# A change to a kernel

A Trainium2 kernel in raw Bass. Each change is traced through the code before it is run; then its result is given, and at the end why.

## The inputs

From the reference program:

~~~python
D_MODEL = 1024
BATCH = 1
SEQ = 256
DEPTH = 2
HEAD_DIM = 64
N_HEADS = D_MODEL // HEAD_DIM
N_HEADS_A = N_HEADS // 4
N_HEADS_B = N_HEADS // 4
N_HEADS_C = N_HEADS - N_HEADS_A - N_HEADS_B
WIDTH_A = N_HEADS_A * HEAD_DIM
WIDTH_B = N_HEADS_B * HEAD_DIM
WIDTH_C = N_HEADS_C * HEAD_DIM
DIFF_DIM = HEAD_DIM // 2
ROPE_THETA = 500000.0
ROPE_FRACTION = 4
Q_BLOCK = 128
MOBA_BLOCK = 256
MOBA_TOPK = 3
MOBA_Q_CHUNK = 32
DILATED_PATTERNS = ((128, 1), (512, 4), (2048, 16))
SW_BLOCK = 128
D_FF = ((8 * D_MODEL // 3 + 255) // 256) * 256
CONV_WIDTH = 3
EPS = 1e-6
NEG_INF = -1e30
DEPTH_2 = 1
SSM_WIDTH = D_MODEL // 2
SSM_GROUP = 16
SSM_GROUPS = SSM_WIDTH // SSM_GROUP
SSM_STATE = 64
DT_MIN = 1e-3
DT_MAX = 1e-1
ATTN_HEADS = 8
ATTN_KV_HEADS = 2
ATTN_WIDTH = ATTN_HEADS * HEAD_DIM
IDX_HEADS = 8
IDX_DIM = 32
TOPK_MAX = 256
ROPE_THETA_2 = 10000.0
NEG_BIG = -1e30
PEER_HEADS = 8
PEER_KEYS = 128
PEER_EXPERTS = PEER_KEYS * PEER_KEYS
PEER_KEY_DIM = 128
PEER_TOPK = 16
def setup_inputs(seed=0):
    out = dict(first_inputs(seed))
    for name, value in second_inputs(seed + 1).items():
        if name != "x":
            out[name + "_2"] = value
    return out
def setup_inputs(seed=0):
    import zlib
    import numpy as np
    out = dict(_drawn_inputs(seed))
    spreads = {}
    factors = {'a_re_2': 200.0,
     'norm_f_g_2': 22.961,
     'a_im_2': 32.4,
     'log_dt_2': 34.992,
     'b_re_2': 35.432,
     'b_im_2': 35.992,
     'c_re_2': 38.952,
     'c_im_2': 38.976}
    for name, (base, spread) in spreads.items():
        noise = np.random.default_rng([zlib.crc32(name.encode()), seed]).standard_normal(out[name].shape)
        drawn = base * np.exp(spread * noise) if base else spread * noise
        out[name] = __import__('jax').numpy.asarray(drawn.astype(out[name].dtype))
    for name, factor in factors.items():
        out[name] = (out[name] * factor).astype(out[name].dtype)
    return out
~~~

## The kernel

This version passes the check below. Parts that the changes do not touch are left out, as marked.

~~~python
import math
from contextlib import ExitStack
import numpy as np
import concourse.bass as bass
from concourse import mybir
F32 = mybir.dt.float32
F32R = mybir.dt.float32r
I32 = mybir.dt.int32
U32 = mybir.dt.uint32
BF16 = mybir.dt.bfloat16
ALU = mybir.AluOpType
ACTF = mybir.ActivationFunctionType
# ... lines 13 to 38 left out
    def up(self, *events):
        self.n += self.step
        for ev in events:
            self.values[ev] = self.n
        return self.sem
class Engine:
    def __init__(self, e, counting):
        self.e, self.counting, self.met = e, counting, {}
    def wait_ge(self, signal, *events):
        if not events:
            value = signal.n
        elif self.counting:
            value = 0
        else:
            value = max(signal.values[ev] for ev in events)
        if value > self.met.get(signal.name, 0):
            self.met[signal.name] = value
            self.e.wait_ge(signal.sem, value)
class Count:
    def then_inc(self, sem, n):
        return self
# ... lines 60 to 62 left out
    tensor_tensor = tensor_scalar = scalar_tensor_tensor = tensor_copy = tensor_reduce = op
    tensor_tensor_scan = tensor_tensor_reduce = copy_predicated = reciprocal = op
    max = max_index = match_replace = op
# ... lines 66 to 72 stand in the diff
            return where.enter_context(nc.sbuf_tensor(name, [128, n], dt))
        gcol_s = scoped(ctx, "gcol", 96)
        xs = scoped(ctx, "xs", 2048)
        ids = scoped(ctx, "ids", 128)
# ... lines 77 to 92 left out
        mix = scoped(sc_l, "mix", 2048)[:, :].rearrange("p (t d) -> p t d", t=2)
        att = scoped(sc_l, "att", 3072)[:, :]
        headtmp = scoped(sc_l, "headtmp", 512)[:, :]
# ... lines 96 to 121 left out
        banks = [ctx.enter_context(nc.psum_tensor(f"bank{i}", [128, 512], F32)) for i in range(8)]
        def signal(name, step=1):
            return Signal(ctx.enter_context(nc.semaphore(name)), name, step)
# ... lines 125 to 133 stand in the diff
            first[name] = len(plan)
            plan.extend(units)
        def quarters(w, split=True):
            return [(w[:, h * 1024:h * 1024 + 1024], 1024, split) for h in range(w.shape[1] // 1024)]
        WOUT = [(0, 0), (0, 1), (1, 0), (1, 1), (0, 2), (1, 2), (0, 3), (1, 3)]
        for L in range(DEPTH):
# ... lines 140 to 146 stand in the diff
        stage(("row", "n", 2), [(rows_d[5], 1024, False)])
        FILL = ["qqqq", "uqq", "qqk", "ugg", "ggg", "ugg", "ggg", "gg"]
        kinds = "u" + "".join(FILL) + "gggg"
        left = {"u": [(wu_d[n], 1024, False) for n in range(4)], "q": quarters(wqkv_d[0], False) + quarters(wqkv_d[1], False),
                "k": [(wqk_d, 320, False)], "g": sum([quarters(wga_d[n], False) for n in range(4)], [])}
        of_kind = {a: [len(plan) + i for i, b in enumerate(kinds) if b == a] for a in left}
        stage("wu", [left[a].pop(0) for a in kinds])
# ... lines 154 to 166 left out
        held, halves_of, before, halved = [], [], {}, {}
# ... lines 168 to 240 left out
        def sml(c, n):
            return sml_s[:, c:c + n]
# ... lines 243 to 248 stand in the diff
        maskC = con(K_MC, 512).rearrange("p (t k) -> p t k", t=2)
        maskD = con(K_MD, 512).rearrange("p (t k) -> p t k", t=2)
        pos_i = stat(2).bitcast(I32)
        neghalf = stat(8)
        ss, ms, rstd, rstg, sqg = stat(4), stat(2), stat(2), stat(2), stat(2)
# ... lines 254 to 256 left out
        ang, ra, rb, rn = stat(24), stat(24), stat(24), stat(24)
# ... lines 258 to 269 left out
        m8 = stat(8)
        convs = [sml(S_CONV + 176 * L, 176).rearrange("p (n j) -> p n j", j=4) for L in range(DEPTH)]
# ... lines 272 to 277 stand in the diff
        view = [qkv[:, :, 768 * g:768 * g + 512].rearrange("p t (u d) -> p t u d", d=32 if g == DIFF else 64) for g in range(4)]
        out_bank = {DIFF: (4, 7), DIL0: (4, 4), DIL1: (7, 7), CAUSAL: (4, 4)}
# ... lines 280 to 363 left out
        def RT(n):
# ... lines 365 to 368 left out
        S = RT(4096).rearrange("p (t n c) -> p t n c", t=2, n=16)
# ... lines 370 to 373 left out
        pos = RT(128).bitcast(U32).rearrange("p (h k) -> p h k", h=8)
# ... lines 375 to 393 left out
        bank_of = {}
        def ps(*item):
            return banks[bank_of[item]][:, :]
# ... lines 397 to 400 left out
        def quad(bank, n=4):
# ... lines 402 to 409 left out
        def sp(q):
            q.e.dma_start(x[:, 1, :], x_d[:, 1, :]).then_inc(x1_in.up("x"), 16)
# ... lines 412 to 419 left out
            q.e.dma_start(out_d[tcols(0), :], xg[:, 0, :]).then_inc(out_sent.up("first"), 16)
            q.wait_ge(dve_out, ("fin", 1))
            q.e.dma_start(out_d[tcols(1), out_half[0]], xg[:, 1, out_half[0]]).then_inc(out_sent.up("second"), 16)
            q.wait_ge(out_sent, "first", "second", "last")
        def pe(p):
            emptied = [None] * 8
            turn = [0]
# ... lines 427 to 429 left out
            def claim(b):
                if emptied[b]:
                    p.wait_ge(emptied[b][0], *emptied[b][1:])
# ... lines 433 to 449 left out
            def turned(st, src, ncol, ts, after, of=range(8)):
                for t in ts:
                    for k0, n in parts(st, 0, ncol // 4):
                        b = rot(of)
                        claim(b)
                        p.wait_ge(*after(t, k0 // 4))
                        for k in range(n):
                            m = p.e.transpose(banks[b][:, k * 128:k * 128 + 128], src[:, t, (k0 + k) * 128:(k0 + k + 1) * 128], ids[:, :])
# ... lines 458 to 463 stand in the diff
                        b = rot()
                        claim(b)
                        p.wait_ge(dve_out, ("nrm", st, t))
                        for k in range(4):
                            m = p.e.transpose(banks[b][:, k * 128:k * 128 + 128], src[:, t, (4 * q + k) * 128:(4 * q + k + 1) * 128], ids[:, :])
                        m.then_inc(pe_out.up(("T", st, t, q)), 1)
                        bank_of["T", st, t, q] = b
# ... lines 471 to 522 left out
            def ready_tokens(st):
                return lambda t, k: p.wait_ge(dve_out, ("hT", st, t, part_of(st, k)))
            def whole_at(st, t, q):
                p.wait_ge(dve_out if q else act_out, ("hT", st, t, q))
            def ready_whole(st):
                return lambda t, k: whole_at(st, t, k // 4)
            def ready_whole_both(st):
# ... lines 530 to 535 stand in the diff
                    claim(score_bank(i))
                    ready(i)
                for i in pair:
# ... lines 539 to 541 left out
                    emptied[b] = (dve_out, ("msk", tag, i))
# ... lines 543 to 564 left out
            def kept_streaming(n, b):
                claim(b)
                for k in range(n):
                    p.e.transpose(banks[b][:, 128 * (k % 4):128 * (k % 4) + 128], ids[:, :], ids[:, :])
            p.wait_ge(id_in, "id")
            turned(("n", 0), mix, 8, (0, 1), lambda t, q: (dve_out, ("nrm", ("n", 0), t, q)))
            for L in range(DEPTH):
# ... lines 572 to 575 left out
                def v_ready(i):
                    n = (1, 2, 4, 5)[maps1[i][8]]
                    p.wait_ge(dve_out, ("ev", "win", L, n, 0))
                    p.wait_ge(act_out, ("ev", "win", L, n, 1))
                def qk_turned(js, of=(0, 1)):
                    for j in js:
                        b = rot(of)
                        claim(b)
                        p.wait_ge(pool_out if j // 4 else dve_out, ("rope", L, j // 4))
# ... lines 585 to 590 left out
                def out_turned(g, of):
                    b = rot(of)
                    claim(b)
                    p.wait_ge(dve_out, ("mix", L, g))
# ... lines 595 to 627 left out
                def out_unit(j, halves, between=()):
                    n, h = WOUT[j]
                    i = first["wout", L] + j
                    for t in halves:
                        if t == 0:
                            unit(i)
                        b = (5, 6, 7, 1)[2 * n + t]
                        if h == 0:
                            claim(b)
                        m = mm3(banks[b][:, :], [hT(("n",), 2 * h + k, tcols(t)) for k in range(2)], [unit_pair(i, k, 2, slice(0, 512)) for k in range(2)], h == 0, h == 3,
                                lambda k: p.wait_ge(dve_out, ("mT", L, h)))
                        if h == 3:
                            bank_of[("wout", L), n, t] = b
                            emptied[b] = (dve_out, ("xa", L, t, n))
                            m.then_inc(pe_out.up(("mm", ("wout", L), n, t), ("used", i) if t else None), 1)
                        elif t:
                            m.then_inc(pe_out.up(("used", i)), 1)
                        if t == 0:
                            for c in between:
                                att_steps_of(c)
# ... lines 648 to 658 left out
                for j in range(6):
# ... lines 660 to 669 left out
                            out_turned(g, (0, 1))
                    if j == 5:
# ... lines 672 to 692 stand in the diff
                acc = [[rot() for _ in range(2)] for _ in range(2)]
                for f, t in down_order:
                    i = first["wdown", L] + f
                    if t == 0:
                        unit(i)
                    for n in range(2):
# ... lines 699 to 701 left out
                        p.wait_ge(pool_out, ("y", L, f))
# ... lines 703 to 760 left out
            def state_out(m):
# ... lines 762 to 766 left out
                p.wait_ge(pool_out, ("prod", 2 * m + 1))
# ... lines 768 to 775 left out
            def queries_turned(j):
# ... lines 777 to 782 left out
                elif j == 6:
                    p.wait_ge(pool_out, "ropeI")
# ... lines 785 to 838 left out
            up = by_tokens("wsu", range(first["wsu"], n_units), 2, 512, 2, 2, 0, lambda t, k: p.wait_ge(dve_out, ("glu", k // 2)), lambda n, t: (dve_out, ("gs", n, t)), of=(6, 7), whole=gt2)
            def attention_up(t, n):
                b = 2 * t + n
                for h in range(2):
# ... lines 843 to 847 left out
                    p.wait_ge(act_out, ("hT", "ya", t))
# ... lines 849 to 858 left out
            def ya_turned(t):
# ... lines 860 to 864 left out
                m.then_inc(pe_out.up(("T", "ya", t)), 1)
# ... lines 866 to 972 left out
        def act(a):
            def load(out, src, sig, ev):
                a.e.dma_start(out, src).then_inc(sig.up(ev), 16)
            at = [0]
            def stream(i):
                stream_up_to(until[i])
            def stream_up_to(last):
                while at[0] <= last:
                    u = at[0]
                    at[0] += 1
                    if plan[u][2]:
# ... lines 984 to 986 left out
                        a.e.activation(high_of(u), raw_of(u), ACTF.Copy).then_inc(act_hi.up(("hi", u)), 1)
            def do(out, src, f, ev, **kw):
                a.e.activation(out, src, f, **kw).then_inc(act_out.up(ev), 1)
            def squares(st, t, src, spare, n, *after):
                a.wait_ge(*after)
# ... lines 992 to 994 left out
            def stream_to_norm(st, first_u, row, buf, ev):
                for h in range(4):
# ... lines 997 to 1000 left out
                    if h == 3:
                        half_squares(st, 1, buf, 1, dve_out, ev + (1, 1))
                        turned(st, (0,), 2)
                    stream(first_u + h)
                stream(row)
                turned(st, (1,), 2)
            def turned(st, ts, nq):
                for t in ts:
# ... lines 1009 to 1014 stand in the diff
                if held_by(maps, i) is not None:
                    a.wait_ge(pe_out, ("eT", tag, held_by(maps, i) // 2 * 2))
                do(buf[:, 1024 + 256 * (i % NB):1024 + 256 * (i % NB) + 128 * nk], buf[:, 256 * (i % NB):256 * (i % NB) + 128 * nk], ACTF.Exp, ("ex", tag, i),
                   bias=mx[:, i:i + 1], scale=-1.0, accum_out=den[:, den_of(maps, i):den_of(maps, i) + 1])
            def weights_copied(tag, maps, buf, c):
                if pair_of(maps, c) and c // 2 % 2:
                    a.wait_ge(pe_out, ("eT", tag, c))
# ... lines 1022 to 1027 stand in the diff
            stream_up_to(first["win", 0])
            load(con_s[:, 0:K_W - 128], consts_d[:, 128:K_W], con_in, "con")
            load(sml(0, S_W), smalls_d, sml_in, "sml")
            turned(("n", 0), (0, ), 2)
            stream_up_to(first["win", 0] + 1)
            turned(("n", 0), (1, ), 2)
            stream(0)
            for L in range(DEPTH):
# ... lines 1036 to 1052 left out
                for k in range(24):
                    if k == 0 and L:
                        turned(("n", 1), (1,), 2)
                    if k % 4 == 3:
                        a.wait_ge(pe_out, ("mm", ("win", L), k // 4, 1))
                        do(qkv[:, 1, k // 4 * 512:k // 4 * 512 + 512], ps(("win", L), k // 4, 1), ACTF.Copy, ("ev", "win", L, k // 4, 1))
                    qk_turned(QK_TURNS[L].get(k, ()))
                    stream(first["win", L] + k)
                    if k == 0 and L == 0:
                        a.wait_ge(dve_out, "ra")
                        do(sinP, ra, ACTF.Sin, "sinP")
                        a.wait_ge(dve_out, "rb")
# ... lines 1065 to 1070 left out
                    if k == STATES[0] - 1 and L == 0:
                        a.wait_ge(sml_in, "sml")
# ... lines 1073 to 1078 left out
                for j in range(6):
# ... lines 1080 to 1092 left out
                    if j == 5:
                        for g in OUT_TURNS[5]:
# ... lines 1095 to 1109 stand in the diff
                def y_high(f):
                    a.wait_ge(pool_out, ("ym", L, f))
                    do(yTh[:, f, :], cb[f % 4][0], ACTF.Copy, ("yh", L, f))
                if L == 0:
                    do(sn, t16[0], ACTF.Sin, "sn")
                    do(sh, t16[0], ACTF.Sin, "sh", scale=0.5)
                    do(cn, t16[2], ACTF.Sin, "cn")
                for f in range(NTILE):
                    stream(first["wup", L] + 2 * f)
                    stream(first["wup", L] + 2 * f + 1)
                    if f >= 4:
# ... lines 1121 to 1131 stand in the diff
                for f, t in down_order:
                    if f == NTILE - 1 and L:
                        squares("g", t, x[:, t, :], hn2[:, t, :], 0, dve_out, ("xd", L, t, 1))
                        a.wait_ge(act_out, ("sq", "g", t, 0))
                        squares("g", t, mix[:, t, :], hn2[:, t, :], 1, dve_out, ("xg", t))
# ... lines 1137 to 1146 left out
            a.wait_ge(pe_out, ("used", first["wdown", 1] + NTILE - 1))
            a.e.dma_start(ssb[:, 0:1024], wsm_d[:, 0:1024]).then_inc(wsb_in.up("wsb"), 16)
            a.e.dma_start(cw, wsm_d[:, 1024:2048]).then_inc(wsc_in.up("wsc"), 16)
            for t in range(2):
                a.wait_ge(pe_out, ("T", ("n", 2), t, 0))
                do(hTw[:, 0:4, tcols(t)], quad(ps("T", ("n", 2), t, 0)), ACTF.Copy, ("hT", ("n", 2), t, 0))
# ... lines 1153 to 1160 left out
            def queries():
                for n in range(2):
                    for h in range(4):
                        if h == 3:
                            for t in range(2):
                                a.wait_ge(pe_out, ("mm", "wqkv", n, t))
                                do(proj[:, t, n * 512:(n + 1) * 512], ps("wqkv", n, t), ACTF.Copy, ("ev", "wqkv", n, t))
                        yield
            def index_queries():
                for t in range(2):
                    a.wait_ge(pe_out, ("mm", "wqk", 0, t))
                    do(proj[:, t, 1024:1064], ps("wqk", 0, t)[:, 0:40], ACTF.Copy, ("ev", "wqk", 0, t))
# ... lines 1173 to 1186 left out
            def index_scores(i):
                t, h = idx_of[i]
                a.wait_ge(pe_out, ("idx", i))
                a.wait_ge(pool_out, ("prod", N_REL))
                do(rel[t][:, h:8:4, :], ps("idx", i)[:, 0:256 * t + 256].rearrange("p (s k) -> p s k", s=2), ACTF.Relu, ("rel", i))
            fill = {"q": queries(), "k": index_queries(), "g": gates_projected()}
            for m, f in [(m, f) for m in range(8) for f in range(len(FILL[m]))]:
                if (m, f) == (N_ROPE + 1, 1):
                    a.wait_ge(pool_out, "ropeI")
# ... lines 1196 to 1198 left out
                    a.wait_ge(pool_out, "ropeK")
# ... lines 1200 to 1214 left out
            def ya_turned(t):
                a.wait_ge(pe_out, ("T", "ya", t))
                do(hTw[:, 0:4, tcols(t)], quad(banks[4 + t]), ACTF.Copy, ("hT", "ya", t))
            for c in range(0, 20, 2):
# ... lines 1219 to 1224 left out
                if c == C_GLU:
                    for t in range(2):
                        a.wait_ge(act_out, ("ev", "wga", 3, t))
# ... lines 1228 to 1244 left out
            a.wait_ge(dve_out, ("nrm", ("f", 2), 1, 1))
            a.e.dma_start(spill_d, xs[:, :]).then_inc(spilled.up("spill"), 16)
# ... lines 1247 to 1254 left out
                    do(S[:, t, n:n + 4, :], quad(ps("S", t, n)), ACTF.Copy, ("S", t, n))
# ... lines 1256 to 1282 left out
            for j in range(128):
# ... lines 1284 to 1287 left out
                if j == 4:
                    a.wait_ge(spilled, "spill")
                    a.wait_ge(dve_out, ("G", N_GR - 1))
                    a.e.dma_start(xs[:, :], spill_d).then_inc(back_in.up("back"), 16)
# ... lines 1292 to 1299 left out
            a.wait_ge(pool_out, ("rs", "o", 1))
            do(xg[:, 1, out_half[1]], xg[:, 1, out_half[1]], ACTF.Identity, ("fin", 1), scale=rstd[:, 1:2])
            a.wait_ge(act_out, ("fin", 1))
            a.e.dma_start(out_d[tcols(1), out_half[1]], xg[:, 1, out_half[1]]).then_inc(out_sent.up("last"), 16)
        def dve(v):
            at = [0]
            def stream(i):
                stream_up_to(until[i])
            def stream_up_to(last):
                while at[0] <= last:
                    u = at[0]
                    at[0] += 1
                    if plan[u][2] and lower[u] == "d":
                        v.wait_ge(act_hi, ("hi", u))
                        v.e.tensor_tensor(low_of(u), raw_of(u), high_of(u).bitcast(F32), ALU.subtract).then_inc(dve_lo.up(("lo", u)), 1)
            def tt(out, a, b, op, ev=None, alone=False):
                if not alone:
                    v.wait_ge(dve_out)
                v.e.tensor_tensor(out, a, b, op).then_inc(dve_out.up(ev), 1)
# ... lines 1319 to 1327 left out
            def copy(out, a, ev=None, alone=False):
                if not alone:
                    v.wait_ge(dve_out)
                v.e.tensor_copy(out, a).then_inc(dve_out.up(ev), 1)
# ... lines 1332 to 1337 left out
            def mean(st, t, halves=True):
                v.wait_ge(act_out, ("sq", st, t, 1 if halves else 0))
                if halves:
# ... lines 1341 to 1357 stand in the diff
                        halves_low(st, k, n, tcols(t), quad(ps("T", st, t, k), n), ("hTh", st, t, k), ("hT", st, t, k))
            def reduced(out, src, tmp, quarter, ev):
                ts(tmp, src, 1.0 / TWO_PI, quarter, ALU.mult, ALU.add)
                ts(tmp, tmp, MAGIC, None, ALU.add, None)
                ts(tmp, tmp, MAGIC, None, ALU.subtract, None)
# ... lines 1363 to 1369 left out
            def opening():
                v.wait_ge(pos_in, "pos")
                v.wait_ge(con_in, "con")
# ... lines 1373 to 1378 left out
                v.wait_ge(sml_in, "sml")
# ... lines 1380 to 1465 left out
            def masked(tag, maps, buf, i):
                nk, mask, scale, b = maps[i][0], maps[i][4], maps[i][5], score_bank(i)
# ... lines 1468 to 1479 left out
            def to_norm(st, tag, first_u, row, buf, ev):
                def added(n, t):
                    v.wait_ge(pe_out, ("mm", tag, n, t))
                    add_to_x(n, t, ps(tag, n, t), ev + (t, n))
# ... lines 1484 to 1508 left out
            for L in range(DEPTH):
                spare = [mix[:, t, c:c + 128] for t in range(2) for c in (768, 896)]
                def difference(t):
# ... lines 1512 to 1528 left out
                    v.wait_ge(pool_out, ("rs", DIFF, L, t))
# ... lines 1530 to 1567 left out
                def added(t, n):
                    v.wait_ge(pe_out, ("mm", ("wout", L), n, t))
                    add_to_x(n, t, ps(("wout", L), n, t), ("xa", L, t, n))
                for k in range(24):
                    if k == 0 and L:
                        turned(("n", 1), (1,), 2)
                        v.wait_ge(pe_out, ("mm", ("win", L), 0, 0))
                        copy(qkv[:, 0, 0:512], ps(("win", L), 0, 0), ("ev", "win", L, 0, 0), alone=True)
                    elif k == 0 or k % 4 == 3 and k > 3:
                        v.wait_ge(pe_out, ("mm", ("win", L), k // 4, 0))
                        copy(qkv[:, 0, k // 4 * 512:k // 4 * 512 + 512], ps(("win", L), k // 4, 0), ("ev", "win", L, k // 4, 0), alone=True)
# ... lines 1579 to 1584 left out
                    if k == 3:
                        v.wait_ge(act_out, "cosP", ("ev", "win", L, 0, 1))
# ... lines 1587 to 1589 left out
                for j in range(6):
# ... lines 1591 to 1602 left out
                        att_step(c)
                    if j == 5:
# ... lines 1605 to 1633 stand in the diff
                        next(constants_, None)
                tables = phase_tables(L)
                for f, t in down_order:
# ... lines 1637 to 1640 left out
                    if f == NTILE - 1:
# ... lines 1642 to 1644 left out
                        if L:
# ... lines 1646 to 1651 left out
                            v.wait_ge(pool_out, ("rs", "g", t))
# ... lines 1653 to 1655 left out
                            v.wait_ge(pool_out, ("rs", ("n", 2), t))
# ... lines 1657 to 1659 left out
                            v.e.scalar_tensor_tensor(hn2[:, t, :], mix[:, t, :], sqg[:, t:t + 1], raw_of(row2), ALU.mult, ALU.mult
                                                     ).then_inc(dve_out.up(("nrm", ("n", 2), t), ("used", row2) if t else None), 1)
# ... lines 1662 to 1670 left out
            for t in range(2):
                v.wait_ge(pe_out, ("T", ("n", 2), t, 1))
                copy(hTw[:, 4:8, tcols(t)], quad(ps("T", ("n", 2), t, 1)), ("hT", ("n", 2), t, 1), alone=True)
            krb = kr.unsqueeze(2).broadcast_to([128, 16, 32])
            kib = ki.unsqueeze(2).broadcast_to([128, 16, 32])
            v.wait_ge(wsb_in, "wsb")
# ... lines 1677 to 1682 left out
            v.wait_ge(wsc_in, "wsc")
# ... lines 1684 to 1724 left out
            def scanned(n):
                if n:
                    v.wait_ge(pool_out, ("prod", n - 1))
# ... lines 1728 to 1732 left out
            for n in range(16):
                products_summed(n)
                scanned(n)
                if n == 2 * N_ROPE + 1:
                    cosA = con(K_CA, 64).rearrange("p (t f) -> p t f", t=2)
                    sinA = con(K_SA, 64).rearrange("p (t f) -> p t f", t=2)
                    v.wait_ge(act_out, ("ev", "wqkv", 1, 1))
# ... lines 1740 to 1799 left out
                    copy(S[:, t, n:n + 4, :], quad(ps("S", t, n)), ("S", t, n), alone=True)
# ... lines 1801 to 1846 left out
            def sel_turned(t):
                bank = banks[2 + t]
                v.wait_ge(pe_out, ("sel", t))
                v.wait_ge(spilled, "spill")
# ... lines 1851 to 1903 left out
            v.wait_ge(back_in, "back")
            v.wait_ge(slot_in[slot[first["row", "o"]]], ("raw", first["row", "o"]))
            row = raw_of(first["row", "o"])
            for t in range(2):
                for n in range(2):
                    half = out_half[n]
# ... lines 1910 to 1915 left out
            v.wait_ge(pool_out, ("rs", "o", 0))
            ts(xg[:, 0, :], xg[:, 0, :], rstd[:, 0:1], None, ALU.mult, None, ("fin", 0))
            v.wait_ge(pool_out, ("rs", "o", 1))
            ts(xg[:, 1, out_half[0]], xg[:, 1, out_half[0]], rstd[:, 1:2], None, ALU.mult, None, ("fin", 1))
        def pool(g):
            at = [0]
            def stream(i):
                while at[0] <= until[i]:
                    u = at[0]
                    at[0] += 1
                    if plan[u][2] and lower[u] == "p":
                        g.wait_ge(act_hi, ("hi", u))
                        g.e.tensor_tensor(low_of(u), raw_of(u), high_of(u).bitcast(F32), ALU.subtract).then_inc(pool_lo.up(("lo", u)), 1)
            def tt(out, a, b, op, ev=None, alone=False):
                if not alone:
                    g.wait_ge(pool_out)
                g.e.tensor_tensor(out, a, b, op).then_inc(pool_out.up(ev), 1)
# ... lines 1933 to 1935 left out
            def stream_to_norm(st, first_u, row):
                root(st, 0)
                g.wait_ge(dve_out, ("nrm", st, 0, 1))
                stream(first_u)
                root(st, 1)
                g.wait_ge(dve_out, ("nrm", st, 1, 1))
# ... lines 1942 to 1958 left out
            g.e.memset(neghalf, -0.5).then_inc(pool_out.up("neghalf"), 1)
            for t in range(2):
                root(("n", 0), t)
            g.wait_ge(dve_out, ("nrm", ("n", 0), 1, 1))
            stream(0)
            for L in range(DEPTH):
# ... lines 1965 to 1968 left out
                for k in range(24):
                    if k < 23:
                        stream(first["win", L] + k)
                    if k in ROPES and ROPES[k] != DIFF:
                        g.wait_ge(dve_out, ("ev", "win", L, k // 4, 0), ("rope", L, DIFF))
                        g.wait_ge(act_out, "cosP", ("ev", "win", L, k // 4, 1))
                        rope(view[ROPES[k]], 8, cosp[:, :, 4:12], sinp[:, :, 4:12], spare, ("rope", L, ROPES[k]))
                    if k == 23:
                        stream(first["win", L] + k)
                    if k in (15, 19):
# ... lines 1979 to 1990 stand in the diff
                for f in range(NTILE):
                    stream(first["wup", L] + 2 * f)
                    stream(first["wup", L] + 2 * f + 1)
                    g.wait_ge(act_out, ("silu", L, f))
                    g.wait_ge(dve_out, ("conv", L, f, 1))
                    tt(cb[f % 4][0], cb[f % 4][2], cb[f % 4][1], ALU.mult, ("ym", L, f))
# ... lines 1997 to 1999 left out
                for f, t in down_order:
                    if f == NTILE - 1:
                        if L:
                            root("g", t)
                            root(("n", 2), t)
                            g.wait_ge(dve_out, ("nrm", ("n", 2), t))
                        else:
                            root(("n", 1), t)
                            g.wait_ge(dve_out, ("nrm", ("n", 1), t, 1))
# ... lines 2009 to 2012 left out
            for n in range(16):
# ... lines 2014 to 2020 left out
                if n == 2 * N_ROPE + 1:
                    cosI = con(K_CI, 32).rearrange("p (t f) -> p t f", t=2)
                    sinI = con(K_SI, 32).rearrange("p (t f) -> p t f", t=2)
                    g.wait_ge(act_out, ("ev", "wqk", 0, 1))
# ... lines 2025 to 2027 left out
                    g.wait_ge(act_out, ("ev", "wqkv", 1, 1))
# ... lines 2029 to 2050 left out
        for engine in (pe, sp, act, dve, pool):
# ... lines 2052 to 2083 left out
        for dim, kc, ks in ((64, K_CA, K_SA), (32, K_CI, K_SI)):
# ... lines 2085 to 2097 left out
def feat(v):
    return v.reshape(-1, 128).T
def layout(i):
# ... lines 2101 to 2106 left out
    for l in range(DEPTH):
        cv = np.stack([feat(np.asarray(i["conv_w"][l][j])) for j in range(3)] + [feat(np.asarray(i["conv_b"][l]))], axis=2)
        s[:, S_CONV + 176 * l:S_CONV + 176 * l + 176] = cv.reshape(128, 176)
        for j, n in enumerate(("lambda_q1", "lambda_k1", "lambda_q2", "lambda_k2")):
            s[:, S_LAM + 128 * l + 32 * j:S_LAM + 128 * l + 32 * j + 32] = np.asarray(i[n])[l]
        s[:, S_GD + 64 * l:S_GD + 64 * l + 64] = np.asarray(i["g_diff"])[l]
    s[:, S_DSK:S_DSK + 4] = feat(np.asarray(i["d_skip_2"])[0])
    s[:, S_LDT:S_LDT + 16] = np.repeat(np.asarray(i["log_dt_2"])[0].reshape(16, 2), 64, axis=1).T
# ... lines 2115 to 2120 stand in the diff
    rows = np.concatenate([np.arange(s, s + 256) for s in (0, 512, 768, 256)])
    a["win"] = np.stack([slabs(w_in[l][:, cols], 512) for l in range(DEPTH)])
    a["wout"] = np.stack([slabs(np.asarray(i["w_out"])[l][rows], 512) for l in range(DEPTH)])
    up = np.asarray(i["w_up"]).reshape(DEPTH, 8, 128, 2, NTILE, 128)
    a["wup"] = up.transpose(0, 4, 3, 2, 1, 5).reshape(DEPTH, 2 * NTILE, 128, 1024)
    a["wdown"] = np.asarray(i["w_down"]).reshape(DEPTH, NTILE, 128, 1024)
# ... lines 2127 to 2146 left out
    a["wout2"] = slabs(np.asarray(i["w_out_2"])[0], 512)
    a["wpq"] = slabs(np.asarray(i["peer_wq_2"])[0], 128)
    keys = np.stack([np.asarray(i["peer_k1_2"])[0], np.asarray(i["peer_k2_2"])[0]], axis=1)
    a["keys"] = keys.reshape(16, 128, 128).transpose(2, 0, 1).reshape(128, 2048)
    u = np.asarray(i["peer_u_2"])[0].reshape(128, 128, 8, 128)
    a["ut"] = u.transpose(1, 3, 2, 0).reshape(128, 128, 1024)
# ... lines 2153 to 2159 stand in the diff
    from concourse.bass_utils import run_bass_kernel_spmd as _run
    nc = _bacc.Bacc("TRN2", target_bir_lowering=False, num_devices=1, dynamic_dma_scratch_size=1024)
    made = layout(inputs)
    arrays, args = {}, []
    for name in _ORDER:
# ... lines 2165 to 2172 left out
~~~

## The check

Each version is built for the chip and then run in the instruction-level simulator with its race detector on. The run must end, and the outputs must be finite and agree with the reference within bounds. A version can fail by a data race, a semaphore race, a deadlock, NaN or inf, wrong values, a read of memory that it has not written, or a refusal by the build. The simulator fills memory that was never written with NaN and refuses most reads of bytes that still belong to an earlier tile.

## Change 1, to the kernel above

~~~diff
--- before.py
+++ after.py
@@ -66,7 +66,7 @@
 def tcols(t):
     return slice(t * 128, (t + 1) * 128)
 ALLC = slice(0, 256)
-def program(nc, x_d, pos_d, consts_d, smalls_d, win_d, wout_d, wup_d, wdown_d, rows_d, wu_d, wqkv_d, wqk_d, wga_d, wsm_d,
+def program(nc, x_d, pos_d, consts_d, smalls_d, gcol_d, win_d, wout_d, wup_d, wdown_d, rows_d, wu_d, wqkv_d, wqk_d, wga_d, wsm_d,
             wglu_d, wsu_d, wau_d, wout2_d, wpq_d, keys_d, ut_d, vt_d, out_d, spill_d):
     with ExitStack() as ctx:
         def scoped(where, name, n, dt=F32):
@@ -125,9 +125,9 @@
         pe_out, act_out, dve_out, pool_out = [signal(n) for n in ("pe_out", "act_out", "dve_out", "pool_out")]
         act_hi, dve_lo, pool_lo = [signal(n) for n in ("act_hi", "dve_lo", "pool_lo")]
         slot_in = [signal(f"slot{i}_in", 16) for i in range(6)]
-        x0_in, x1_in, pos_in, id_in, con_in, sml_in, wsb_in, wsc_in, out_sent, spilled, back_in = [
-            signal(n, 16) for n in ("x0_in", "x1_in", "pos_in", "id_in", "con_in", "sml_in", "wsb_in", "wsc_in", "out_sent", "spilled", "back_in")]
-        signals = [pe_out, act_out, dve_out, pool_out, act_hi, dve_lo, pool_lo, x0_in, x1_in, pos_in, id_in, con_in, sml_in, wsb_in, wsc_in,
+        x0_in, x1_in, pos_in, id_in, g_in, con_in, sml_in, wsb_in, wsc_in, out_sent, spilled, back_in = [
+            signal(n, 16) for n in ("x0_in", "x1_in", "pos_in", "id_in", "g_in", "con_in", "sml_in", "wsb_in", "wsc_in", "out_sent", "spilled", "back_in")]
+        signals = [pe_out, act_out, dve_out, pool_out, act_hi, dve_lo, pool_lo, x0_in, x1_in, pos_in, id_in, g_in, con_in, sml_in, wsb_in, wsc_in,
                    out_sent, spilled, back_in] + slot_in
         plan, first = [], {}
         def stage(name, units):
@@ -140,7 +140,6 @@
             stage(("row", "n", L), [(rows_d[L], 1024, False)])
             stage(("win", L), sum([quarters(win_d[L, n]) for n in range(6)], []))
             stage(("wout", L), [quarters(wout_d[L, n])[h] for n, h in WOUT])
-            stage(("row", "f", L), [(rows_d[2 + L], 1024, False)])
             stage(("wup", L), [(wup_d[L, f], 1024, True) for f in range(2 * NTILE)])
             stage(("wdown", L), [(wdown_d[L, f], 1024, True) for f in range(NTILE)])
         stage(("row", "g"), [(rows_d[4], 1024, False)])
@@ -243,6 +242,15 @@
         def hT_of(st):
             o = 16 if st[0] == "f" else 0
             return [w[:, o:o + 2048].rearrange("p (k t) -> p k t", k=8) for w in (hh, hl)]
+        def gcol(st, k):
+            return gcol_s[:, 8 * (st[1] + 2 * (st[0] == "f")) + k:8 * (st[1] + 2 * (st[0] == "f")) + k + 1]
+        def blocks(st, t):
+            return ((0, 2), (2, 2), (4, 2), (6, 2)) if st[0] == "f" and t else ((0, 4), (4, 4))
+        def block_of(st, t, k):
+            return [(k0, n) for k0, n in blocks(st, t) if k0 <= k < k0 + n][0]
+        def turned_block(st, t, k):
+            k0 = block_of(st, t, k)[0]
+            return ps("T", st, t, k0)[:, (k - k0) * 128:(k - k0) * 128 + 128]
         def hT(st, k, cols):
             return [w[:, k, cols] for w in hT_of(st)]
         iota = con(K_IOTA, 128)
@@ -272,6 +280,7 @@
         cb = [[att[:, 768 * s + 256 * j:768 * s + 256 * j + 256] for j in range(3)] for s in range(4)]
         ta = headtmp[:, 0:256].rearrange("p (h d) -> p h d", h=4)
         tb = headtmp[:, 256:512].rearrange("p (h d) -> p h d", h=4)
+        root_rows, root_cols = headtmp[:, 0:256], headtmp[:, 256:512]
         NB = 4
         DIFF, DIL0, DIL1, CAUSAL = range(4)
         qk_cols = [768 * g + 128 * j for g in range(4) for j in range(4)]
@@ -458,6 +467,15 @@
                         m.then_inc(pe_out.up(("T", st, t, k0)), 1)
                         bank_of["T", st, t, k0] = b
                         emptied[b] = (dve_out, ("hT", st, t, k0))
+            def x_turned(st, t, k0, b, *after):
+                claim(b)
+                p.wait_ge(*after)
+                n = block_of(st, t, k0)[1]
+                for k in range(k0, k0 + n):
+                    m = p.e.transpose(banks[b][:, (k - k0) * 128:(k - k0) * 128 + 128], x[:, t, k * 128:(k + 1) * 128], ids[:, :])
+                m.then_inc(pe_out.up(("T", st, t, k0)), 1)
+                bank_of["T", st, t, k0] = b
+                emptied[b] = (dve_out, ("hT", st, t, k0 + n - 1))
             def turned_whole(st, src, ts):
                 for t in ts:
                     for q in range(2):
@@ -530,6 +548,8 @@
                 return lambda k: (whole_at(st, 0, k // 4), whole_at(st, 1, k // 4))
             def ready_both(st):
                 return lambda k: p.wait_ge(dve_out, ("hT", st, 0, part_of(st, k)), ("hT", st, 1, part_of(st, k)))
+            def ready_blocks(st):
+                return lambda k: p.wait_ge(dve_out, ("hT", st, 0, k), ("hT", st, 1, k))
             def scores(tag, maps, c, ready):
                 pair = pair_of(maps, c)
                 for i in pair:
@@ -672,21 +692,36 @@
                         for g in OUT_TURNS[5]:
                             out_turned(g, (0, ))
                     out_unit(j, (0, 1), between)
-                for t in range(2):
-                    for j in (6, 7):
-                        out_unit(j, (t, ))
-                kept_streaming(8, 0)
-                for t, n in ((0, 22), (1, 6)):
-                    turned(("f", L), mix, 8, (t, ), lambda t, q: (dve_out, ("nrm", ("f", L), t, q)), of=(2, 3, 4, 5, 7))
-                    kept_streaming(n, 0)
+                st = ("f", L)
+                out_unit(6, (0, ))
+                out_unit(7, (0, ))
+                out_unit(6, (1, ))
+                free = ((0, 2, 3, 4, 7, 1), (0, 2, 5, 7, 6, 1))[L]
+                x_turned(st, 0, 0, free[0], dve_out, ("xa", L, 0, 0))
+                out_unit(7, (1, ))
+                x_turned(st, 1, 0, free[1], dve_out, ("xa", L, 1, 0))
+                x_turned(st, 1, 2, free[2], dve_out, ("xa", L, 1, 0))
+                x_turned(st, 0, 4, free[3], dve_out, ("xa", L, 0, 1))
+                x_turned(st, 1, 4, free[4], dve_out, ("xa", L, 1, 1))
+                x_turned(st, 1, 6, free[5], dve_out, ("xa", L, 1, 1))
+                turn[0] += 6
                 for f in range(NTILE):
+                    if f == 1:
+                        b = free[0]
+                        claim(b)
+                        p.wait_ge(dve_out, ("rb", st))
+                        for t in range(2):
+                            m = p.e.transpose(banks[b][:, tcols(t)], root_rows[:, tcols(t)], ids[:, :])
+                        m.then_inc(pe_out.up(("RT", st)), 1)
+                        bank_of["RT", st] = b
+                        emptied[b] = (dve_out, ("R", st))
                     b = rot()
                     claim(b)
                     for half in range(2):
                         i = first["wup", L] + 2 * f + half
                         unit(i)
                         m = mm3(banks[b][:, 256 * half:256 * half + 256], [unit_pair(i, k, 8, tcols(0)) for k in range(8)],
-                                [hT(("f", L), k, ALLC) for k in range(8)], True, True, ready_both(("f", L)))
+                                [hT(("f", L), k, ALLC) for k in range(8)], True, True, ready_blocks(("f", L)))
                         m.then_inc(pe_out.up(("used", i), ("up", L, f, half)), 1)
                     bank_of["up", L, f] = b
                     emptied[b] = (dve_out, ("conv", L, f, 1))
@@ -1009,6 +1044,11 @@
                     for k, n in parts(st, 0, nq):
                         a.wait_ge(pe_out, ("T", st, t, k))
                         do(hT_of(st)[0][:, k:k + n, tcols(t)], quad(ps("T", st, t, k), n), ACTF.Copy, ("hTh", st, t, k))
+            def x_high(st, t, ks):
+                for k in ks:
+                    a.wait_ge(pe_out, ("T", st, t, block_of(st, t, k)[0]))
+                    a.wait_ge(g_in, "g")
+                    do(hT_of(st)[0][:, k, tcols(t)], turned_block(st, t, k), ACTF.Identity, ("hTh", st, t, k), scale=gcol(st, k))
             def exps(tag, maps, buf, i):
                 nk, scale = maps[i][0], maps[i][5]
                 a.wait_ge(dve_out, ("msk", tag, i))
@@ -1022,6 +1062,7 @@
                     do(*turned_pair(maps, buf, c), ACTF.Copy, ("eTc", tag, c))
             load(x[:, 0, :], x_d[:, 0, :], x0_in, "x")
             load(ids[:, :], consts_d[:, 0:128], id_in, "id")
+            load(gcol_s[:, 0:32], gcol_d, g_in, "g")
             load(pos_i, pos_d, pos_in, "pos")
             for t in range(2):
                 squares(("n", 0), t, x[:, t, :], mix[:, t, :], 0, (x0_in, x1_in)[t], "x")
@@ -1095,15 +1136,16 @@
                             out_turned(g)
                     stream(first["wout", L] + j)
                 st, ev = ("f", L), ("xa", L)
+                stream(first["wout", L] + 6)
+                x_high(st, 0, range(4))
                 half_squares(st, 0, mix, 0, dve_out, ev + (0, 0))
+                x_high(st, 1, range(4))
+                x_high(st, 0, range(4, 8))
+                x_high(st, 1, range(4, 8))
                 half_squares(st, 0, mix, 1, dve_out, ev + (0, 1))
-                stream(first["wout", L] + 6)
                 half_squares(st, 1, mix, 0, dve_out, ev + (1, 0))
                 half_squares(st, 1, mix, 1, dve_out, ev + (1, 1))
-                turned(st, (0,), 2)
                 stream(first["wout", L] + 7)
-                stream(first["row", "f", L])
-                turned(st, (1,), 2)
                 if L:
                     a.wait_ge(dve_out, ("phase", 0))
                     do(tab_half[0], tab_half[0], ACTF.Sin, ("tab", 0), scale=SIN_SCALE)
@@ -1121,11 +1163,10 @@
                         a.wait_ge(pool_out, ("y", L, f - 4))
                     for half in range(2):
                         col = convs[L][:, f + NTILE * half, :]
-                        a.wait_ge(pe_out, ("up", L, f, 1))
+                        a.wait_ge(dve_out, ("upR", L, f))
                         do(cb[f % 4][half], ps("up", L, f)[:, 256 * half:256 * half + 256], ACTF.Identity, ("c", L, f, half), scale=col[:, 2:3], bias=col[:, 3:4])
-                        if half == 0:
-                            a.wait_ge(dve_out, ("conv", L, f, 0))
-                            do(cb[f % 4][2], cb[f % 4][0], ACTF.Silu, ("silu", L, f))
+                    a.wait_ge(dve_out, ("conv", L, f, 0))
+                    do(cb[f % 4][2], cb[f % 4][0], ACTF.Silu, ("silu", L, f))
                     if f:
                         y_high(f - 1)
                 y_high(NTILE - 1)
@@ -1341,17 +1382,23 @@
                     ts(ms[:, t:t + 1], ss[:, 2 * t + 1:2 * t + 2], ss[:, 2 * t:2 * t + 1], EPS, ALU.add, ALU.add, ("ms", st, t))
                 else:
                     ts(ms[:, t:t + 1], ss[:, 2 * t:2 * t + 1], EPS, None, ALU.add, None, ("ms", st, t))
-            def scale(st, t, buf, row, qs=(0, 1)):
+            def scale(st, t, buf, row):
                 v.wait_ge(pool_out, ("rs", st, t))
                 v.wait_ge(slot_in[slot[row]], ("raw", row))
                 v.wait_ge(dve_out)
-                for q in qs:
+                for q in range(2):
                     half = slice(512 * q, 512 * q + 512)
                     v.e.scalar_tensor_tensor(buf[:, t, half], x[:, t, half], rstd[:, t:t + 1], raw_of(row)[:, half], ALU.mult, ALU.mult
                                              ).then_inc(dve_out.up(("nrm", st, t, q), ("used", row) if t and q else None), 1)
             def halves_low(st, k0, n, cols, src, hi, ev):
                 v.wait_ge(act_out, hi)
                 tt(hT_of(st)[1][:, k0:k0 + n, cols], src, hT_of(st)[0][:, k0:k0 + n, cols].bitcast(F32), ALU.subtract, ev, alone=True)
+            def x_low(st, t, ks):
+                for k in ks:
+                    v.wait_ge(act_out, ("hTh", st, t, sum(block_of(st, t, k)) - 1))
+                    v.wait_ge(g_in, "g")
+                    v.e.scalar_tensor_tensor(hT_of(st)[1][:, k, tcols(t)], turned_block(st, t, k), gcol(st, k), hT_of(st)[0][:, k, tcols(t)].bitcast(F32),
+                                             ALU.mult, ALU.subtract).then_inc(dve_out.up(("hT", st, t, k)), 1)
             def turned(st, ts_, nq, q0=0):
                 for t in ts_:
                     for k, n in parts(st, q0, nq):
@@ -1605,29 +1652,36 @@
                         for g in OUT_TURNS[5]:
                             out_turned(g)
                     stream(first["wout", L] + j)
-                st, row = ("f", L), first["row", "f", L]
+                st = ("f", L)
                 added(0, 0)
                 added(0, 1)
+                added(1, 0)
+                x_low(st, 0, range(4))
+                added(1, 1)
+                x_low(st, 1, range(4))
+                for k in range(4, 8):
+                    for t in range(2):
+                        x_low(st, t, (k, ))
                 stream(first["wout", L] + 6)
+                stream(first["wout", L] + 7)
                 mean(st, 0)
-                added(1, 0)
-                scale(st, 0, mix, row, (0,))
-                added(1, 1)
-                scale(st, 0, mix, row, (1,))
                 mean(st, 1)
-                turned(st, (0,), 1)
-                scale(st, 1, mix, row)
-                turned(st, (0,), 2, 1)
-                turned(st, (1,), 2)
-                stream(first["wout", L] + 7)
-                stream(row)
+                v.wait_ge(pool_out, ("rs", st, 0), ("rs", st, 1))
+                copy(root_rows.rearrange("p (a n) -> p a n", a=2), rstd[:, 0:2].unsqueeze(2).broadcast_to([128, 2, 128]), ("rb", st))
                 for f in range(NTILE):
+                    if f == 0:
+                        stream(first["wup", L])
+                        v.wait_ge(pe_out, ("RT", st))
+                        copy(root_cols, ps("RT", st)[:, 0:256], ("R", st))
+                    both = ps("up", L, f)[:, :].rearrange("p (h t) -> p h t", h=2)
+                    v.wait_ge(pe_out, ("up", L, f, 1))
+                    tt(both, both, root_cols.unsqueeze(1).broadcast_to([128, 2, 256]), ALU.mult, ("upR", L, f))
                     stream(first["wup", L] + 2 * f)
                     stream(first["wup", L] + 2 * f + 1)
                     for half in range(2):
                         col, c = convs[L][:, f + NTILE * half, :], cb[f % 4][half]
                         bank = ps("up", L, f)[:, 256 * half:256 * half + 256]
-                        v.wait_ge(act_out, ("c", L, f, half))
+                        v.wait_ge(act_out, ("c", L, f, 1))
                         stt(c[:, 1:256], bank[:, 0:255], col[:, 1:2], c[:, 1:256], ALU.mult, ALU.add)
                         stt(c[:, 2:256], bank[:, 0:254], col[:, 0:1], c[:, 2:256], ALU.mult, ALU.add, ("conv", L, f, half))
                     if L == 0 and f >= 2:
@@ -1979,12 +2033,10 @@
                         difference_root(k // 4 - 3)
                 for j in range(6):
                     stream(first["wout", L] + j)
+                stream(first["wout", L] + 6)
                 for t in range(2):
                     root(("f", L), t)
-                    g.wait_ge(dve_out, ("nrm", ("f", L), t, 1))
-                stream(first["wout", L] + 6)
                 stream(first["wout", L] + 7)
-                stream(first["row", "f", L])
                 def y_low(f):
                     g.wait_ge(act_out, ("yh", L, f))
                     tt(yTl[:, f, :], cb[f % 4][0], yTh[:, f, :].bitcast(F32), ALU.subtract, ("y", L, f))
@@ -2115,6 +2167,7 @@
     s[:, S_ARE:S_ARE + 16] = np.asarray(i["a_re_2"])[0].reshape(16, 128).T
     s[:, S_AIM:S_AIM + 16] = np.asarray(i["a_im_2"])[0].reshape(16, 128).T
     a["smalls"] = s
+    a["gcol"] = np.concatenate([feat(np.asarray(g)) for g in (i["g_mix"][0], i["g_mix"][1], i["g_ffn"][0], i["g_ffn"][1])], axis=1)
     w_in = np.asarray(i["w_in"])
     starts = (0, 256, 512, 1536, 2048, 2560, 1792, 2304, 2816, 768, 1024, 1280)
     cols = np.concatenate([np.arange(s, s + 256) for s in starts])
@@ -2153,7 +2206,7 @@
     v = np.asarray(i["peer_v_2"])[0].reshape(128, 128, 1024)
     a["vt"] = v.transpose(1, 0, 2)
     return a
-_ORDER = ["x", "pos", "consts", "smalls", "win", "wout", "wup", "wdown", "rows", "wu", "wqkv", "wqk", "wga", "wsm", "wglu", "wsu",
+_ORDER = ["x", "pos", "consts", "smalls", "gcol", "win", "wout", "wup", "wdown", "rows", "wu", "wqkv", "wqk", "wga", "wsm", "wglu", "wsu",
           "wau", "wout2", "wpq", "keys", "ut", "vt"]
 def kernel(**inputs):
     import concourse.bacc as _bacc
~~~

### Trace

1. Hunks in order.
- `program` takes `gcol_d`; the DMA semaphore `g_in` joins the list.
- The plan loses `("row", "f", L)`.
- New helpers: `gcol`, `blocks`, `block_of`, `turned_block`. `root_rows` and `root_cols` are `headtmp[:, 0:256]` and `[:, 256:512]`.
- PE gains `x_turned` (raw `x` to PSUM) and `ready_blocks`. The end of wout is reordered, with banks `free[0..5]` and `turn[0] += 6`. At `f == 1`, `root_rows` is transposed into `free[0]`.
- ACT gains `x_high` and the `gcol` load, waits for `upR`, and runs Silu after both halves.
- DVE gains `x_low`, `rb`, `R` and the in-place multiply `upR`; its conv waits for `("c", L, f, 1)`. `scale` loses `qs`.
- Pool loses its `nrm` waits and the row stream.
- `layout` and `_ORDER` gain `gcol`.

2. Is the algebra the same? Formerly (x·rstd·g) went through W. Now PE contracts x·g with W, and DVE multiplies by rstd per token before the conv taps and bias. `copy(root_rows..., rstd...broadcast)` puts rstd[p, t] in 128 columns per t. Its transpose has rstd[token] along the free axis on every partition, tokens 0..127 at `tcols(0)` and the rest at `tcols(1)`. `both` is `(h t)` with t = 256, so `root_cols.unsqueeze(1)` fits both halves. The bias is added by ACT after `upR`, hence unscaled, as it must be.

3. Which gain column is read? `gcol` for `("f", L)` starts at 8·(L+2): 16..23 for L=0, 24..31 for L=1. The array concatenates mix0, mix1, ffn0, ffn1, eight columns each, 32 in all. `load(gcol_s[:, 0:32], gcol_d, g_in, "g")` writes them, and both readers wait for `g_in`. `gcol_s` is 96 wide. `_ORDER` and the signature both put it after smalls. Any other user of `gcol_s` is in left-out lines.

4. Do transposes see the final x? WOUT[6] = (0,3) and WOUT[7] = (1,3). PE runs n0t0, n1t0, n0t1, then `x_turned(st,0,0)` on `xa(0,0)`, columns 0..511. Then comes n1t1, then (1,0) and (1,2) on `xa(1,0)`, (0,4) on `xa(0,1)`, (1,4) and (1,6) on `xa(1,1)`. Each k0 with its n lies in the half waited for.

5. Does `x_high` overwrite mT still being read? "f" tiles start at column 16 of `hh`/`hl`, "n" tiles at 0, so they overlap. `x_high(st,0,range(4))` can run after T(0,0), while `out_unit(7,(1,))` is still to read "n" k=6,7 at t1: columns 1664..1791 and 1920..2047. The writes are 16..143, 272..399, 528..655 and 784..911: disjoint. Earlier matmuls precede the T on PE, and the Trainium skill's TensorE page has matmuls complete in program order. All other blocks wait for a T issued after n1t1. `x_low` waits for `hTh`, so it inherits that order.

6. Bank claims. Out banks are (5,6,7,1) for n0t0, n0t1, n1t0, n1t1. L=0 uses 0,2,3,4,7,1: bank 7 was emptied by `xa(0,1)`, bank 1 by `xa(1,1)`. L=1 uses 0,2,5,7,6,1: bank 5 by `xa(0,0)`, 7 by `xa(0,1)`, 6 by `xa(1,0)`, 1 by `xa(1,1)`. All go through `claim`. Each block's `emptied` is the last `hT` of that block on DVE, and DVE waited for ACT's last `hTh`, so both readers are covered.

7. Do ACT and DVE touch one bank together? The Trainium skill's PSUM page says two engines on one bank and quadrant collide, reads included. `x_low` waits for `("hTh", st, t, sum(block_of(...)) - 1)`, the block's last high copy. In the up phase DVE multiplies the whole bank, ACT waits for `upR`, copies both halves, and DVE's taps wait for `("c", L, f, 1)`. Silu reads SBUF only. The changed waits close this.

8. Operands. `tt(both, both, root_cols...)` has one PSUM input and one SBUF input, and fp32 PSUM output. `x_low` has PSUM in0, a [128,1] SBUF scalar and SBUF in1. The transposes are fp32 with fp32 `ids`. All legal.

9. Circular waits before the ups? DVE does added (0,0), (0,1), (1,0), needing only PE's first three units. `x_low(0, 0..3)` needs ACT after T(0,0). `added(1,1)` needs PE's n1t1, and PE waits by then only for `xa(0,0)` and bank 0's claim. ACT's `stream(wout+6)` now precedes `x_high`; it can want PE's use of unit 5, which PE reaches without ACT's blocks. Old ACT reached `xa(0,1)` before that stream, so unit 7 was prepared by `stream(wout+5)`. Pool's roots need `ms`, which DVE issues after both streams; Pool's `stream(wout+6)` needs only `act_hi`. ACT's squares need only `xa`. No cycle in the printed lines.

10. f=0: PE multiplies units 0 and 1, then transposes `root_rows` at f=1. DVE runs `stream(first["wup", L])` and waits for RT. Is unit 1 lowered by then? Streaming runs ahead: step 9 shows `stream(wout+5)` covering wout+7, two ahead. The `stream(wout+7)` before the RT wait thus already provides unit 1. The `until` table itself is left out.

11. Could RT's claim cycle? If `rot()` at f=0 returned `free[0]` = 0, `emptied[0]` would be `conv(L,0,1)`, which needs `upR`, `R` and RT itself: deadlock. The counter's value is in left-out lines. The lists omit banks 5,6 for L=0 and 3,4 for L=1, and `turn[0] += 6` matches the six blocks. Bank 0 as the first up bank is not shown; the omitted pairs fit first up banks outside `free`, though this is inference and not proof.

12. A middle trip, f=5: PE claims its bank on an earlier `conv`; DVE waits `up(5,1)`, multiplies, and streams. ACT waits `y(L,1)` and `upR`, does c0, c1, waits `conv(5,0)`, does Silu, then y_high(4). Pool waits Silu and `conv(5,1)`. The last trip, f=21, has the same order. Moving Silu after c1 agrees with DVE's new wait; Silu before c1 would have cycled.

13. `headtmp` and `rstd` lifetimes. DVE writes `root_rows` after waiting for both `rs`; PE waits for `rb`; DVE writes `root_cols` after RT. The next `root` writing `rstd` needs a later `ms` from DVE, after `rb`. Whether `constants_` at f>=2 uses `headtmp` is left out. `mix` now receives only the square scratch; `mean` waits on `sq` before later norms.

14. The removed row: `raw_of(row)` and its `used` left together, with the three engines' streams of it. Slots are recomputed from `plan`.

15. Weighing: the riskiest new access is the RT transpose into `free[0]` at f=1, bearing on deadlock if the rotation meets bank 0; no printed line fully closes it, though the bank lists fit it. The overlap in `hh`/`hl` is closed by the T waits and column arithmetic. No fault follows from printed lines, so a pass is forecast.

Verdict before the run: it passes the check (chance of passing: 80 in 100).

### Result

The version passed the check. It also gave the right result on a Trainium2 chip.

## Why change 1 passed

A near version failed with a data race:

~~~text
PsumBankConflict: PSUM bank conflict (core 0): DVE READ(bank5) and the earlier Activation READ(bank5) both use PSUM bank 5, partitions 0-31, and nothing orders them: the earlier instruction is Activation instruction #150 and engine DVE is only synchronized with Activation instructions through #149.
Prior Instruction I-1394 : ACT Activation out=[dt.float32@att_set+256:[[3072, 128], [1, 256]]] in=[dt.float32@bank5_set+256:[[512, 128], [1, 256]], dt.float32@sml_set+91:[[896, 128], [1, 1]], dt.float32@sml_set+90:[[896, 128], [1, 1]], 0] func=ActivationFunctionType.Identity  update:S[act_out]++1
[cut]
~~~

From that version to this one:

~~~diff
--- before.py
+++ after.py
@@ -1682,5 +1682,5 @@
                         col, c = convs[L][:, f + NTILE * half, :], cb[f % 4][half]
                         bank = ps("up", L, f)[:, 256 * half:256 * half + 256]
-                        v.wait_ge(act_out, ("c", L, f, half))
+                        v.wait_ge(act_out, ("c", L, f, 1))
                         stt(c[:, 1:256], bank[:, 0:255], col[:, 1:2], c[:, 1:256], ALU.mult, ALU.add)
                         stt(c[:, 2:256], bank[:, 0:254], col[:, 0:1], c[:, 2:256], ALU.mult, ALU.add, ("conv", L, f, half))
~~~

The easiest place to break is the up-projection bank, which ACT and DVE share. The rule is the PSUM page's: two engines on one bank and quadrant collide, "reads against reads included". The message applies it.

In the kernel before change 1, ACT copied half 0, waited for `("conv", L, f, 0)`, and only then copied half 1. DVE's half 0 taps, gated by `("c", L, f, half)`, therefore never met that copy. Change 1 moves this wait and the Silu behind both copies, so the half 1 copy follows half 0 directly. DVE now has to wait for `("c", L, f, 1)` before either half's taps.

The near version kept `half`. Its message names ACT #150, an Identity activation reading `bank5_set+256` into `att_set+256`, which is the half 1 copy into `cb[0][1]`. DVE was synchronized only through #149, likely the half 0 copy. The DVE instruction is cut off; likely it is a half 0 tap. The only line that differs is this wait.

At the front of each trip, `upR` orders DVE's multiply before ACT's copies. The next user claims the bank on `("conv", L, f, 1)`. The passing version also gave the right result on a chip; no chip run of the near version is shown.

The trace in hindsight. The forecast was right. Step 7 decided it, naming the read-read collision and the wait on `("c", L, f, 1)`; step 12 adds why Silu must follow both copies. Step 12's remark that PE at f=5 claims its bank on an earlier `conv` is unsupported: the body of `rot` is left out, and if it walks all eight banks in turn, the sixth up bank of a layer has had no `conv` in that layer yet. The forecast does not rest on it.

Steps 10 and 11 rested on left-out lines: the `until` table and the value of `turn`. The pass settles that neither unit supply nor the RT claim deadlocks. The near message's bank 5 fits step 11's guess, since bank 5 is not in the list for L=0. The `headtmp` doubt about `constants_` in step 13 is settled for this run.

To carry over. When a wait that kept two engines' reads of one PSUM bank apart is moved past a second read, check that the other engine now waits for the last read of that bank, even when the two read different columns.
